# A change to a kernel

A Trainium2 kernel in raw Bass. Each change is traced through the code before it is run; then its result is given, and at the end why.

## The inputs

From the reference program:

~~~python
D_MODEL = 1024
BATCH = 1
SEQ = 1024
DEPTH = 2
DEC_BATCH = 8
DEC_SEQ = 4
PAST_LEN = 1024
PAGE_SIZE = 128
HEAD_DIM = 128
N_MEM = 256
ML_HEADS = 4
ML_W = ML_HEADS * HEAD_DIM
ML_CHUNK = 128
GM_GROUPS = 4
GM_GW = 128
GM_W = GM_GROUPS * GM_GW
GM_CHUNK = 128
AT_HEADS = 8
AT_KV_HEADS = 2
AT_W = AT_HEADS * HEAD_DIM
KV_W = AT_KV_HEADS * HEAD_DIM
IDX_HEADS = 8
IDX_DIM = 64
TOPK_MAX = 256
Q_BLOCK = 128
XA_HEADS = 4
XA_W = XA_HEADS * HEAD_DIM
ROPE_THETA = 500000.0
ROPE_FRAC = 4
NORM_EPS = 1e-6
N_EVEN = (DEPTH + 1) // 2
N_ODD = DEPTH // 2
EVEN_SPLITS = (ML_W, ML_W, ML_W, ML_W, ML_HEADS, ML_HEADS, ML_W,
               GM_W, GM_W, GM_W,
               XA_W, XA_W)
ODD_SPLITS = (AT_W, KV_W, KV_W, AT_W,
              IDX_HEADS * IDX_DIM, IDX_HEADS, IDX_DIM,
              XA_W, XA_W)
EVEN_IN = sum(EVEN_SPLITS)
ODD_IN = sum(ODD_SPLITS)
EVEN_OUT = ML_W + GM_W + XA_W
ODD_OUT = AT_W + XA_W
kernel_name = 'hybrid_mlstm_gmlp_dsa_decoder_step'
~~~

The reference program's inputs, by name, type and shape:

~~~text
x_prompt: float32 [1, 1024, 1024]
x_sample: float32 [8, 4, 1024]
state_mlstm_C: float32 [1, 8, 4, 128, 128]
state_mlstm_n: float32 [1, 8, 4, 128]
state_mlstm_m: float32 [1, 8, 4]
cache_attn_k: float32 [1, 80, 128, 2, 128]
cache_attn_v: float32 [1, 80, 128, 2, 128]
cache_idx_k: float32 [1, 80, 128, 64]
cache_mem_k: float32 [2, 8, 256, 4, 128]
cache_mem_v: float32 [2, 8, 256, 4, 128]
page_table: int32 [8, 8]
mem_prompt: float32 [1, 256, 1024]
norm_even: float32 [1, 1024]
w_in_even: float32 [1, 1024, 5128]
b_if_even: float32 [1, 8]
mlstm_hnorm: float32 [1, 512]
gmlp_ln_g: float32 [1, 512]
gmlp_ln_b: float32 [1, 512]
gmlp_w: float32 [1, 4, 128, 128]
gmlp_b: float32 [1, 4, 128]
w_out_even: float32 [1, 1536, 1024]
norm_odd: float32 [1, 1024]
w_in_odd: float32 [1, 1024, 4168]
attn_qn: float32 [1, 128]
attn_kn: float32 [1, 128]
w_out_odd: float32 [1, 1536, 1024]
w_mem_kv: float32 [2, 1024, 1024]
mem_qn: float32 [2, 128]
mem_kn: float32 [2, 128]
~~~

## The kernel

This version passes the check below. Parts that the changes do not touch are left out, as marked.

~~~python
import concourse.bass as bass
from concourse import mybir
from contextlib import ExitStack
import numpy as np
F32 = mybir.dt.float32
F32R = mybir.dt.float32r
ALU = mybir.AluOpType
ACT = mybir.ActivationFunctionType
AX = mybir.AxisListType
P = 128
D = 1024
KC = D // P
SEQ = 1024
NB, NT = 8, 4
SMP = NB * NT
TOK = SEQ + SMP
TILES = SEQ // P
HD = 128
NH = 4
MEM = 256
MC = MEM // P
QH, KVH = 8, 2
IH, ID = 8, 64
# ... lines 24 to 30 left out
CW = 512
OUT_CHUNKS = 12
EARLY = 4
# ... lines 34 to 37 left out
class Stage:
# ... lines 39 to 44 left out
    def sb(self, name, shape, dt=F32):
        return self.ctx.enter_context(self.nc.sbuf_tensor(f"{self.name}_{name}", shape, dt))
    def ps(self, name, cols=512):
        return self.ctx.enter_context(self.nc.psum_tensor(f"{self.name}_{name}", [P, cols], F32))
    def sem(self, name, n=None):
        if n is not None:
            return [self.sem(f"{name}{i}") for i in range(n)]
        sem = self.ctx.enter_context(self.nc.semaphore(f"{self.name}_{name}"))
        self.nums.append(sem.num)
        return sem
# ... lines 55 to 67 left out
        for lo, hi in runs:
            self.nc.all_engine_barrier(sems_to_clear=range(lo, hi))
    def block(self, last=False):
# ... lines 71 to 74 left out
        self.eng, self.sem, self.base, self.n, self.per = eng, sem, 0, 0, 0
# ... lines 76 to 81 left out
def split(dve, link, x, hi, lo):
    link(dve.tensor_copy(hi, x))
    return dve.tensor_tensor(lo, x, hi, ALU.subtract)
def products(pe, out, terms):
    last = len(terms) - 1
    for k, ((xh, xl), (wh, wl)) in enumerate(terms):
        pe.matmul(out, xh, wh, start=(k == 0), stop=False)
        pe.matmul(out, xh, wl, start=False, stop=False)
        ins = pe.matmul(out, xl, wh, start=False, stop=(k == last))
# ... lines 91 to 100 left out
def other_constants(G, c, link):
# ... lines 102 to 129 left out
    select(G, link, c.head_row[:, :, :], [[1, NH], [0, P]], 0, -1, ALU.is_equal, 0.0)
# ... lines 131 to 136 left out
def bc(ap, axis, n):
    ap = ap.unsqueeze(axis)
    return ap.broadcast_to([n if i == axis else x for i, x in enumerate(ap.shape)])
def heads(ap, n=NH):
    return ap.rearrange("p (h d) -> p h d", h=n)
EARLY_SLICES = (4, 5, 6)
RAW_LOADS_EVEN = 20
def early_w(c, k):
    return c.scratch[:, D * (k + 1):D * (k + 2)]
# ... lines 146 to 158 stand in the diff
        yl = [s.sb(f"yT_lo{u}", [P, YC, P], F32R) for u in range(2)]
        xb = [s.sb(f"x{u}", [P, D]) for u in range(2)]
        x = lambda t: c.scratch[:, D * t:D * t + D] if t < 2 else xb[t % 2][0:rows_in(t), :]
# ... lines 162 to 174 stand in the diff
        def _(sp):
            def load_y(t):
                if t >= 3:
                    sp.wait_ge(tr, t - 2)
                sp.dma_start(yb[t % 2][0:rows_in(t), :], c.y_even[cols_in(t), :]).then_inc(y_in[t % 2], 16)
            def load_x(t):
                if t >= 4:
                    sp.wait_ge(stored[t % 2], 16 * (t // 2 - 1))
# ... lines 183 to 196 stand in the diff
                load_y(t)
                load_x(t)
        @block.gpsimd
        def _(pool):
            G = nc.gpsimd
# ... lines 202 to 213 stand in the diff
                v = c.ssq[:, t:t + 1]
                pool.wait_ge(sqd, t + 1)
# ... lines 216 to 219 left out
        def _(pe):
            T = nc.tensor
# ... lines 222 to 255 stand in the diff
            product(0, range(3, 4), split=True)
            product(1, range(4))
            for k in range(4, YC):
                product(0, range(k, k + 1), split=True)
                product(1, range(k, k + 1))
                if k == 8:
                    turned(2)
# ... lines 263 to 269 stand in the diff
                    T.transpose(c.banks[:, D * t + P * k:D * t + P * k + P], x(t)[:, P * k:P * k + P], c.ident[:, :])
            sample()
        @block.scalar
        def _(act):
            A = nc.scalar.activation
            def upper(t, parts=range(3)):
                u, rows = t % 2, rows_in(t)
                for j in parts:
                    if j == 0 and t:
                        act.wait_ge(tr, t)
                    if j == 0 and t >= 2:
                        act.wait_ge(mm, t - 1)
# ... lines 282 to 299 stand in the diff
                w_upper(k)
# ... lines 301 to 307 stand in the diff
                A(junk, x(t), ACT.Square, accum_out=c.ssq[:, t:t + 1]).then_inc(sqd, 1)
            for t in range(2, TILES):
                upper(t + 1)
                store(t)
            store(L)
            act.wait_ge(stored[0], 16 * 3)
            act.wait_ge(stored[1], 16 * 2)
        @block.vector
        def _(dve):
            V = nc.vector
            link = Link(dve, dch)
# ... lines 319 to 336 stand in the diff
                V.tensor_tensor(x(t), psO[t % 2][:, :], x(t), ALU.add).then_inc(add, 1)
            def scale(t):
# ... lines 339 to 347 stand in the diff
                w_lower(k)
            lower(2)
# ... lines 350 to 352 left out
            for t in range(2, TILES):
                lower(t + 1)
# ... lines 355 to 358 left out
            for j, e in enumerate(halves):
                dve.wait_ge(mm, T1 + j)
                link(V.tensor_tensor(x(L)[:, e], psO[0][SMP:2 * SMP, e], x(L)[:, e], ALU.add))
                V.tensor_tensor(x(L)[:, e], psO[0][0:SMP, e], x(L)[:, e], ALU.add).then_inc(add, 1)
FIRST_ODD = 3
def index_memory(c, L):
# ... lines 365 to 368 left out
    c.ids_in = L.pool_sem("table_in")
# ... lines 370 to 386 left out
def idle():
    while True:
        yield
def front0_plan():
# ... lines 391 to 403 left out
    for s in range(37, 53):
        plan[s].append("cached")
    for s in range(53, 62):
        plan[s].append("state")
    for s in range(61, 79):
        plan[s].append("chunk")
    for s in range(79, 92):
        plan[s].append("mlp")
    return plan
def layer0_front(nc, c, a, o):
    T1, L = TILES + 1, TILES
    COPY, SILU, SIGM = range(3)
# ... lines 416 to 422 stand in the diff
    cols_in = lambda t: slice(P * t, P * t + rows_in(t))
    V1 = HD + 1
# ... lines 425 to 431 stand in the diff
        gates = s.sb("gates", [P, TOK])
        S, X = s.sb("scratch", [P, 7232]), c.scratch
        BF = mybir.dt.bfloat16
        x = [S[:, D * u:D * u + D] for u in range(2)]
# ... lines 436 to 439 left out
        wm = [X[:, 2048 + 512 * r:2560 + 512 * r] for r in range(WM)]
# ... lines 441 to 465 left out
        before, fade = s.sb("m_before", [NH, 16]), s.sb("fade", [NH, 16])
# ... lines 467 to 488 left out
        gw, gwT = (S[:, at:at + 512].rearrange("p (g t) -> p g t", g=NH) for at in (3072, 6672))
        lg, lb = S[:, 5648:6160], S[:, 6160:6672]
        y0 = S[:, 3584:5120]
        ws, bs, bss = s.sb("ws", [SMP, NH, SMP]), s.sb("bs", [P, NH]), s.sb("bss", [SMP, NH])
        stats, mv = ([s.sb(f"{n}{u}", [P, w]) for u in range(2)] for n, w in (("stats", 6), ("mv", 2)))
        psD = [s.ps(f"acc{u}") for u in range(2)]
# ... lines 495 to 501 stand in the diff
        sqd, rsd, xn, xt, xe, pch, dch = (s.sem(n) for n in ("ssq", "rstd_made", "xn", "transposed", "xT_split",
                                                             "pool_chain", "dve_chain"))
        mem_in, kg_in, wm_in, kst = s.sem("mem_in"), s.sem("key_gammas_and_w_if_in"), s.sem("w_mem_in", WM), s.sem("keys_stored")
# ... lines 505 to 520 left out
        vones, ltr, lqe, lke, lsc, zz, zex, ptd, lmm, vwd, nd, up, cd, gt, hd_, hsd, ssd, hrs, lyd = (s.sem(n) for n in (
# ... lines 522 to 529 left out
        cleared, gwt, gwr, gva, grs, gcen, gvd, gmx, gyd = (s.sem(n) for n in (
# ... lines 531 to 536 left out
        def part(n):
            return sum(kind(i) != COPY for i in range(0, n + 1, T1))
        def evacuated(n):
            of = sum(by_dve(i) == by_dve(n) for i in range(n + 1))
            return (ev_v, of) if by_dve(n) else (ev_a, of)
# ... lines 542 to 568 left out
        def _(sp):
# ... lines 570 to 807 left out
            def load_gu(i):
                t = tile_at(i)
                last = late_gate(i)
# ... lines 811 to 814 left out
                sp.wait_ge(*stored_by(unit_of(E_U if last else E_GB, t)))
                sp.dma_start(u_of(i)[0:rows_in(t), :], c.h_even[cols_in(t), E_U:E_U + CW]).then_inc(gu_in[2 if last else i % 2], 16)
                if not last:
                    sp.dma_start(gg[i % 2][0:rows_in(t), :], c.h_even[cols_in(t), E_GB:E_GB + CW]).then_inc(gu_in[i % 2], 16)
            def store_m(i):
                t = tile_at(i)
                sp.wait_ge(gyd, T1 - 1 if i == T1 - 3 else i + 1)
                done = gst[i % 2] if i < T1 - 1 else c.y_last
                sp.dma_start(c.y_even[cols_in(t), CW:2 * CW], u_of(i)[0:rows_in(t), :]).then_inc(done, 16)
            def loads_mlp():
# ... lines 825 to 838 left out
                for i in range(T1 + 1):
# ... lines 840 to 848 left out
                    if i == 5:
# ... lines 850 to 853 left out
                        sp.dma_start(y0, c.y_even[cols_in(0), :]).then_inc(y0_in, 16)
                    yield
            def dense(n):
# ... lines 857 to 859 left out
                at, t = ORDER[chunk][0], TILE[j]
                sp.wait_ge(*evacuated(n))
# ... lines 862 to 868 stand in the diff
            sp.wait_ge(mystored[0], 16 * 5)
            sp.wait_ge(C0_st[0], 32)
# ... lines 871 to 875 left out
        def _(pool):
            G = nc.gpsimd
            link = Link(pool, pch)
            def load_w(n):
                if n >= RAW:
                    pool.wait_ge(split_d, n - RAW + 1)
                chunk, kk = divmod(n, KC)
                pool.dma_start(raw[n % RAW][:, :], a["w_even"][ORDER[chunk][0] // CW, :, CW * kk:CW * kk + CW]).then_inc(w_in[n % RAW], 16)
# ... lines 884 to 892 left out
            made = Link(pool, c.made)
# ... lines 894 to 979 left out
            def state():
                pool.wait_ge(vmix, NB)
                G.memset(v[1][:, :, HD:V1], 1.0).then_inc(vones, 1)
                for _ in range(7):
                    yield
                gates_of(0)
                yield
                yield
            def chunk():
                for i in range(T1):
                    if i:
                        gates_of(i)
                    squares_of(i)
                    yield
                    rstd_of(i)
                    yield
            def mlp():
# ... lines 997 to 1017 left out
            follow(plan, UNITS, dense, norm=rstds(), keys=keys(), gates=idle(), rows=idle(), mem=squares_mem(), turn=idle(),
                   cached=squares_cached(), state=state(), chunk=chunk(), mlp=mlp())
        @block.tensor
        def _(pe):
# ... lines 1022 to 1165 left out
            def cacheds():
# ... lines 1167 to 1226 left out
            def state():
# ... lines 1228 to 1307 left out
            def chunk():
                turned_qk(1)
                yield
                chunk_scores(1)
                yield
                for i in range(1, T1):
                    chunk_mix(i)
                    if i + 1 < T1:
                        turned_qk(i + 1)
                    yield
                    chunk_update(i)
                    if i + 1 < T1:
                        chunk_scores(i + 1)
                    yield
            def mlp():
# ... lines 1323 to 1331 left out
                def mixed(i):
# ... lines 1333 to 1340 left out
                    ins.then_inc(gmx, 1)
                for i in range(T1 - 1):
                    mixed(i)
                    if i == T1 - 2:
# ... lines 1345 to 1347 left out
                        for j in range(OUT_CHUNKS):
                            T.transpose(c.banks[:, P * j:P * j + P], y0[:, P * j:P * j + P], c.ident[:, :])
# ... lines 1350 to 1353 left out
            follow(plan, UNITS, dense, norm=norms(), keys=keys(), gates=gate_rows(), rows=idle(), mem=mems(), turn=turn(),
                   cached=cacheds(), state=state(), chunk=chunk(), mlp=mlp())
        @block.scalar
# ... lines 1357 to 1362 stand in the diff
                    act.wait_ge(*stored_by(n - ST))
                if in_parts(n):
                    ins = A(st[n % ST][0:SMP, :], psD[n % 2][SMP:2 * SMP, :], ACT.Copy)
                    if kind(n) == COPY:
                        ins.then_inc(tanhs, 1)
                        return
                    ins.then_inc(parts, 1)
                    act.wait_ge(whole, part(n))
                if by_dve(n):
                    A(st[n % ST][0:rows, :], psD[n % 2][0:rows, :], ACT.Tanh).then_inc(tanhs, 1)
                else:
                    A(st[n % ST][0:rows, :], psD[n % 2][0:rows, :], ACT.Copy).then_inc(ev_a, 1)
# ... lines 1375 to 1382 left out
            def w_upper(n):
                act.wait_ge(w_in[n % RAW], 16 * (n // RAW + 1))
                A(wh[:, n, :], raw[n % RAW][:, :], ACT.Copy).then_inc(upper, 1)
            def x_upper(j):
                act.wait_ge(xt, j + 1)
                for h in range(2):
                    rows = rows_in(TILE[j])
                    A(xh[:, 4 * h:4 * h + 4, cols_in(TILE[j])], heads(psB[:, 512 * h:512 * h + 512])[:, :, 0:rows], ACT.Copy).then_inc(upper, 1)
# ... lines 1391 to 1489 left out
            def cacheds():
                front(TILES)
                yield
                for n in range(NB):
                    act.wait_ge(ktr, 2 * n + 1)
                    if n == 0:
                        act.wait_ge(od, TILES)
                    A(ckT[:, :, 0:P], heads(psC[:, 0:512]), ACT.Copy, scale=qn2[:, 0:1]).then_inc(kca, 1)
                    yield
                exps(TILES)
                for _ in range(7):
                    yield
            def state():
                act.wait_ge(ltr, 1)
                A(sqT, psB[:, 0:P], ACT.Copy).then_inc(lqe, 1)
                yield
                act.wait_ge(zz, 1)
                A(sZ, sZ, ACT.Exp).then_inc(zex, 1)
                yield
                for _ in range(5):
                    yield
                act.wait_ge(it2, NH)
                A(sT, psB[:, 512:512 + P], ACT.Copy).then_inc(itc, 1)
                yield
                act.wait_ge(it3, 1)
                for h in range(NH):
                    ins = A(num[0:SMP, h, 0:HD], psB[0:SMP, P * h:P * h + P], ACT.Copy, scale=col(L, W_, h))
                ins.then_inc(ind, 1)
                yield
# ... lines 1519 to 1534 left out
            def chunk():
                queries_of(1)
                yield
                exps_of(1)
                yield
                for i in range(1, T1):
                    inter_of(i)
                    if i + 1 < T1:
                        queries_of(i + 1)
                    yield
# ... lines 1545 to 1552 stand in the diff
            link = Link(dve, dch)
            def slice_w(n):
                chunk, r, from_ = n // KC, n % RING, raw[n % RAW]
                dve.wait_ge(w_in[n % RAW], 16 * (n // RAW + 1))
                if n >= RING:
                    was, kk = divmod(n - RING, KC)
                    if kk < KC // 2:
                        dve.wait_ge(freed, KC // 2 * was + kk + 1)
                    else:
                        dve.wait_ge(mm, T1 * (was + 1))
                if ORDER[chunk][1] != COPY:
                    link(V.tensor_scalar(wh[:, r, :], from_[:, :], 0.5, None, ALU.mult))
                    V.scalar_tensor_tensor(wl[:, r, :], from_[:, :], 0.5, wh[:, r, :], ALU.mult, ALU.subtract).then_inc(split_d, 1)
# ... lines 1566 to 1571 stand in the diff
                    acc = psD[n % 2][0:SMP, :]
                    dve.wait_ge(parts, part(n))
                    V.tensor_tensor(acc, acc, st[n % ST][0:SMP, :], ALU.add).then_inc(whole, 1)
                if chunk + 1 < len(ORDER):
# ... lines 1576 to 1581 left out
                if by_dve(n):
                    dve.wait_ge(tanhs, evacuated(n)[1])
                    y = st[n % ST][0:rows, :]
                    if kind(n) == COPY:
                        V.tensor_tensor(y, y, psD[n % 2][0:SMP, :], ALU.add).then_inc(ev_v, 1)
                    elif kind(n) == SILU:
                        V.scalar_tensor_tensor(y, y, 1.0, psD[n % 2][0:rows, :], ALU.add, ALU.mult).then_inc(ev_v, 1)
                    else:
                        V.tensor_scalar(y, y, 1.0, 0.5, ALU.add, ALU.mult).then_inc(ev_v, 1)
            def norms():
# ... lines 1592 to 1596 left out
                def w_lower(n):
                    dve.wait_ge(upper, n + 1 + 2 * (n >= RAW))
                    V.tensor_tensor(wl[:, n, :], raw[n % RAW][:, :], wh[:, n, :], ALU.subtract).then_inc(split_d, 1)
                def x_lower(j):
                    t = TILE[j]
                    for h in range(2):
                        k4, from_ = slice(4 * h, 4 * h + 4), heads(psB[:, 512 * h:512 * h + 512])[:, :, 0:rows_in(t)]
                        dve.wait_ge(upper, RAW + 1 + h if j == 0 else KC + 3 + h)
# ... lines 1605 to 1773 left out
            def cacheds():
                sums(TILES)
                dve.wait_ge(qe, T1)
                dve.wait_ge(ystored[1], 16 * 4)
                dve.wait_ge(qt, TILES)
                for g in range(NH):
                    ins = V.tensor_tensor(qTm[:, g, :, :], bc(qTs[:, g, :], 1, NB), c.seq_cols[:, :, :], ALU.mult)
                ins.then_inc(masked, 1)
                yield
                for n in range(NB):
                    dve.wait_ge(ktr, 2 * n + 2)
                    if n == 0:
                        dve.wait_ge(od, TILES)
                    V.tensor_scalar(ckT[:, :, P:2 * P], heads(psC[:, 512:1024]), qn2[:, 0:1], None, ALU.mult).then_inc(kcd, 1)
                    if n == 1:
                        each_rstd()
                    yield
                maxima(TILES)
                dve.wait_ge(ex, T1)
                V.reciprocal(rows_tot[:, :], rows_tot[:, :]).then_inc(rcp, 1)
                dve.wait_ge(rcp, T1)
                V.tensor_scalar(pr[:, 0:MEM], pr[:, 0:MEM], rows_tot[:, :], None, ALU.mult).then_inc(pn, 1)
                yield
                dve.wait_ge(pt, T1)
                for j in range(MC):
                    V.tensor_tensor(pTm[j], bc(heads(psC[:, P * j:P * j + P]), 2, NB), bc(c.seq_cols[:, :, :], 1, NH), ALU.mult).then_inc(pm, 1)
                for _ in range(5):
                    yield
                gated_rows()
                yield
# ... lines 1804 to 1842 left out
            def state():
# ... lines 1844 to 1923 left out
            def chunk():
                keys_of(1)
                yield
                V.memset(C, 0.0).then_inc(cd, 1)
                exponents(1)
                mean_squares(0)
                weights(1)
                yield
                for i in range(1, T1):
                    y_of(i - 1)
                    values(i)
                    total(i)
                    h_of(i)
                    if i + 1 < T1:
                        keys_of(i + 1)
                    yield
                    if i + 1 < T1:
                        exponents(i + 1)
                    mean_squares(i)
                    state_of(i)
                    if i + 1 < T1:
                        weights(i + 1)
                    yield
            def norm(i):
# ... lines 1948 to 1952 left out
                V.tensor_scalar(y[0:rows, :], y[0:rows, :], mv[u][0:rows, 0:1], mv[u][0:rows, 1:2],
                                ALU.subtract, ALU.mult).then_inc(gcen, 1)
            def mixed(i):
                u, rows = i % 2, rows_in(TILE[i])
                dve.wait_ge(gmx, i + 1)
# ... lines 1958 to 1963 left out
            def gated(i):
                u, rows = i % 2, rows_in(TILE[i])
                gate = st[(UNITS - T1 + i) % ST] if late_gate(i) else gg[u]
                V.tensor_tensor(u_of(i)[0:rows, :], u_of(i)[0:rows, :], gate[0:rows, :], ALU.mult).then_inc(gyd, 1)
            def mlp():
# ... lines 1969 to 1973 left out
                V.tensor_tensor(gwT, heads(psA[:, 0:512]), bc(c.causal[:, :], 1, NH), ALU.mult).then_inc(gwr, 1)
                dve.wait_ge(ws_in, 40 * 16)
                V.tensor_tensor(ws[:, :, :], ws[:, :, :], bc(c.causal[0:SMP, 0:SMP], 1, NH), ALU.mult).then_inc(gwr, 1)
                norm(1)
                yield
                for i in range(T1):
                    if i == T1 - 2:
                        mixed(T1 - 2)
                        dve.wait_ge(*evacuated(UNITS - 2))
                        gated(T1 - 2)
                        mixed(T1 - 1)
                    if 0 < i < T1 - 1:
                        mixed(i - 1)
                        gated(i - 1)
# ... lines 1988 to 1995 stand in the diff
def front_plan():
    UNITS = 8 * (TILES + 1)
# ... lines 1998 to 2024 left out
def layer1_front(nc, c, a, o):
    T1, B, FIRST, K, N = TILES + 1, TILES, TOPK // P, TOPK, PAST + NT
    ORDER = ((3, False), (4, False), (7, True), (0, False), (1, False), (2, False), (5, True), (6, True))
    WK, RING, RAW, ST, PAGED = IH + ID, 12, 4, 3, 3
    UNITS = len(ORDER) * T1
# ... lines 2030 to 2042 left out
    cols_in = lambda t: slice(P * t, P * t + rows_in(t))
    plan, amid = front_plan()
    with Stage(nc, "front") as s:
        xh, xl = s.sb("xT_hi", [P, KC, TOK + SMP], F32R), s.sb("xT_lo", [P, KC, TOK], F32R)
        wh, wl = (s.sb(n, [P, RING, CW], F32R) for n in ("w_hi", "w_lo"))
        raw = c.raw
        st = [s.sb(f"st{r}", [P, CW]) for r in range(ST)]
# ... lines 2050 to 2097 left out
        psD = [s.ps(f"acc{u}") for u in range(2)]
# ... lines 2099 to 2101 left out
        split_d, freed, mm, ev_a, ev_v, tanhs, stored = (
            s.sem("weights_split"), s.sem("slices_free"), s.sem("products"), s.sem("evacuated_by_act"),
            s.sem("evacuated_by_dve"), s.sem("tanhs"), s.sem("stored", ST))
# ... lines 2105 to 2125 left out
        xhi, whi = s.sem("first_xT_upper"), s.sem("first_weights_upper")
# ... lines 2127 to 2140 left out
        def part(n):
            return sum(ORDER[m // T1][1] for m in range(2 * T1 - 2, n + 1, T1))
        def evacuated(n):
            of = sum(by_dve(m) == by_dve(n) for m in range(n + 1))
            return (ev_v, of) if by_dve(n) else (ev_a, of)
# ... lines 2146 to 2306 left out
        def _(pool):
            G = nc.gpsimd
            link, link2 = Link(pool, pch), Link(pool, pch2)
            def load_w(q):
                if q >= RAW:
                    pool.wait_ge(split_d, q - RAW + 1)
                chunk, k = divmod(q, KC)
                pool.dma_start(raw[q % RAW][:, :], a["w_odd"][ORDER[chunk][0], :, CW * k:CW * k + CW]).then_inc(c.raw_in[q % RAW], 16)
# ... lines 2315 to 2329 left out
            def rstds():
# ... lines 2331 to 2334 left out
                for t in range(2, T1):
# ... lines 2336 to 2339 left out
                    link(G.tensor_tensor(v, v, c.eps[0:rows, 0:1], ALU.add))
                    G.tensor_tensor(r, v, c.half[0:rows, 0:1], ALU.pow).then_inc(rsd, 1)
                    yield
                yield
            def rotates():
                for t in range(T1):
                    rows, u = rows_in(t), t % 2
                    pool.wait_ge(*evacuated(t))
                    pool.wait_ge(wkd, t + 1)
                    pool.wait_ge(rope_in, 32)
# ... lines 2350 to 2437 left out
            follow(plan, UNITS, dense, amid, norm=rstds(), prep=rotates(), smp=doubles(), index=blocks(), find=idle(), mem=squares_mem(),
                   cached=squares_cached(), qk=heads_ready(), copy=idle(), cached_copy=idle(), decide=idle())
        @block.tensor
        def _(pe):
            T = nc.tensor
            def half(n, side):
# ... lines 2444 to 2461 left out
                for k in range(KC // 2 * side, KC // 2 * side + KC // 2):
# ... lines 2463 to 2471 left out
                    else:
                        T.matmul(out[0:rows, :], xh[:, k, to], wh[:, r, :], start=(k == 0), stop=False, skip_group_check=True)
                        T.matmul(out[0:rows, :], xh[:, k, to], wl[:, r, :], start=False, stop=False, skip_group_check=True)
                        ins = T.matmul(out[0:rows, :], xl[:, k, to], wh[:, r, :], start=False, stop=(k == KC - 1),
                                       skip_group_check=True)
# ... lines 2477 to 2612 left out
            def cacheds():
# ... lines 2614 to 2672 left out
        def _(act):
# ... lines 2674 to 2722 left out
            def w_upper(q):
                from_, there = slice_in(q)
                act.wait_ge(*there)
                A(wh[:, q, :], from_, ACT.Copy).then_inc(whi, 1)
# ... lines 2727 to 2857 left out
            def cacheds():
                front(TILES)
                yield
                act.wait_ge(qn_in, 16)
                for b in range(NB):
                    act.wait_ge(ktr, 2 * b + 1)
                    if b == 0:
                        act.wait_ge(od, TILES)
                    A(ckT[:, :, 0:P], heads(psC[:, 0:512]), ACT.Copy, scale=qn[:, 0:1]).then_inc(kca, 1)
                    yield
                for _ in range(7):
                    yield
# ... lines 2870 to 2973 left out
                def w_lower(q):
                    dve.wait_ge(whi, q + 1 + (q >= KC // 2))
                    V.tensor_tensor(wl[:, q, :], slice_in(q)[0], wh[:, q, :], ALU.subtract).then_inc(split_d, 1)
# ... lines 2977 to 3311 left out
def layer1_back(nc, c, a, o):
    T1, L, B = TILES + 1, TILES, TILES
    SC = HD ** -0.5
    QK, H10, N = (QH + KVH) * HD, QH + KVH, PAST + NT
    JOBS, UNITS, KRING, TRING, RAW = QH * B, 16, 4, 6, 4
# ... lines 3317 to 3320 left out
    cols_in = lambda t: slice(P * t, P * t + rows_in(t))
    block_of = lambda g: g // QH
    width = lambda g: (block_of(g) + 1) * P
    halves = lambda g: [(k, min(512, width(g) - k)) for k in range(0, width(g), 512)]
# ... lines 3325 to 3331 left out
    with Stage(nc, "back") as s:
        with Stage(nc, "back_first") as first:
            G = first.sb("smp", [P, 2 * OUT_CHUNKS * D])
            F = first.sb("scratch", [P, 7168])
        wh, wl = (s.sb(n, [P, OUT_CHUNKS, D], F32R) for n in ("w_hi", "w_lo"))
# ... lines 3337 to 3369 left out
        yh, yl = ([t[:, at:at + 1536].rearrange("p (k q) -> p k q", q=P) for t in yt] for at in (0, 1536))
        psS, psX = s.ps("s", 1024), s.ps("x", 1024)
        psT, psO = c.banks[:, 0:1024], c.banks[:, 1024:2048]
# ... lines 3373 to 3379 left out
        made, vst, outs = s.sem("made"), s.sem("v_stored"), s.sem("outs")
        g_in, stored = s.sem("gate_in", 2), s.sem("y_stored", 2)
# ... lines 3382 to 3389 left out
        y_in, x_in, ytr, yhi, ylo, mm, add, fin = (s.sem("y_in", 2), s.sem("x_in", 2), s.sem("y_transposed"), s.sem("upper"), s.sem("lower"),
                                                   s.sem("products"), s.sem("sums_added"), s.sem("out_stored", 2))
# ... lines 3392 to 3529 left out
            def load_x(j):
                t, u = TILE[j], j % 2
                if j >= 2:
                    sp.wait_ge(fin[u], 16 * (j // 2))
                sp.dma_start(x[u][0:rows_in(t), :], x_rows(t)).then_inc(x_in[u], 16)
# ... lines 3535 to 3642 left out
        def _(pe):
# ... lines 3644 to 3670 left out
            def smp_scores(m):
# ... lines 3672 to 3676 left out
                for n in range(KVH):
                    for q in range(4):
                        u, e = 4 * m + q, slice(32 * q, 32 * q + 32)
                        ins = T.matmul(bankY[e, :], qz[:, n, seq_of(u), e], skT[u % TRING][:, n, :], start=(n == 0), stop=(n == 1),
                                       skip_group_check=True)
# ... lines 3682 to 3792 left out
            def product(j):
                rows, u = rows_in(TILE[j]), j % 2
                acc = (psS, psO)[u]
# ... lines 3796 to 3802 left out
                for k in range(0 if j == T1 - 1 else OUT_CHUNKS):
                    for e in HALVES:
                        if j == 0:
                            T.matmul(acc[0:2 * SMP, e], yh[0][:, k, 0:2 * SMP], wh[:, k, e], start=(k == 0), stop=False, skip_group_check=True)
                            ins = T.matmul(acc[0:2 * SMP, e], yh[0][:, k, 0:2 * SMP], wl[:, k, e], start=False, stop=(k == OUT_CHUNKS - 1),
                                           skip_group_check=True)
# ... lines 3809 to 3811 left out
                        ins = T.matmul(acc[0:rows, e], yl[u][:, k, 0:rows], wh[:, k, e], start=False, stop=(k == OUT_CHUNKS - 1),
                                       skip_group_check=True)
# ... lines 3814 to 3833 left out
        def _(act):
# ... lines 3835 to 3925 left out
            def upper(j):
                u, rows = j % 2, rows_in(TILE[j])
                if j >= 2:
                    act.wait_ge(mm, j - 1)
                for m, bank in enumerate((psT[:, 0:512], bankX, bankY)):
                    act.wait_ge(ytr, 3 * j + m + 1)
                    A(yh[u][:, 4 * m:4 * m + 4, 0:rows], heads(bank)[:, :, 0:rows], ACT.Copy).then_inc(yhi, 1)
# ... lines 3933 to 3942 left out
        def _(dve):
            V = nc.vector
            link = Link(dve, dch)
            def preps():
                for todo in STEPS:
                    for p, step in todo:
# ... lines 3949 to 3957 left out
                        if step == 2:
                            dve.wait_ge(rsd, 1)
                            link(V.tensor_tensor(y, y, bc(ssq[u][0:rows, :], 2, HD), ALU.mult))
                            for lo, hi, j, n in ((0, QH * HD, 0, QH), (QH * HD, QK, 1, KVH)):
                                part = heads(qk[u][0:rows, lo:hi], n)
# ... lines 3963 to 4073 left out
            def lower(j):
                u, rows = j % 2, rows_in(TILE[j])
                for m, bank in enumerate((psT[:, 0:512], bankX, bankY)):
                    dve.wait_ge(yhi, 3 * j + m + 1)
                    to = yl[u][:, 4 * m:4 * m + 4, 0:rows] if j else yh[0][:, 4 * m:4 * m + 4, SMP:2 * SMP]
                    V.tensor_tensor(to, heads(bank)[:, :, 0:rows], yh[u][:, 4 * m:4 * m + 4, 0:rows], ALU.subtract).then_inc(ylo, 1)
# ... lines 4080 to 4107 left out
def decoder(nc, a, o, stop=99):
    c = Names()
    with Stage(nc, "all") as st, nc.allow_non_contiguous_dma(reason="columns of a few hundred elements"):
# ... lines 4111 to 4123 left out
        keysT1, vals1 = st.sb("mem_keysT1", [P, NH, MEM]), st.sb("mem_vals1", [P, MC, NH * HD])
# ... lines 4125 to 4127 left out
        c.y_even = nc.dram_tensor("y_even", [TOK, 1536], F32).ap()
        c.y_odd = nc.dram_tensor("y_odd", [TOK, 1536], F32).ap()
        c.bias_rows = nc.dram_tensor("bias_rows", [SMP, 8, PAST + NT], F32).ap()
        c.x1 = nc.dram_tensor("x1", [TOK, D], F32).ap()
        X = st
        c.scratch = X.sb("scratch", [P, 5120])
        c.raw = [X.sb(f"w{u}", [P, CW])[:, :] for u in range(4)]
        c.ssq, c.rstd = X.sb("ssq", [P, 2]), X.sb("rstd", [P, 2])
        c.lowest, c.over = X.sb("lowest", [P, 7]), X.sb("over", [P, 7])
        S, H = c.scratch, QH + KVH
# ... lines 4138 to 4141 left out
        c.qk_ssq = [S[:, 5024 + H * u:5024 + H * u + H] for u in range(2)]
        c.key_page = lambda r, p: c.raw[2 * r + p // 2][:, 256 * (p % 2):256 * (p % 2) + 256]
        c.banks = X.ps("banks", 2048)
# ... lines 4145 to 4161 stand in the diff
            layer1_front(nc, c, a, o)
            if stop < 8: return
            layer1_back(nc, c, a, o)
def laid_out(inputs):
    f = {n: np.ascontiguousarray(v) for n, v in inputs.items()}
    def chunks(w, columns):
        k = w.reshape(KC, P, -1).transpose(1, 0, 2)
        return np.ascontiguousarray(np.stack([k[:, :, q:q + CW] for q in columns]).reshape(len(columns), P, KC * CW))
# ... lines 4170 to 4206 left out
~~~

## The check

Each version is built for the chip and then run in the instruction-level simulator with its race detector on. The run must end, and the outputs must be finite and agree with the reference within bounds. A version can fail by a data race, a semaphore race, a deadlock, NaN or inf, wrong values, a read of memory that it has not written, or a refusal by the build. The simulator fills memory that was never written with NaN and refuses most reads of bytes that still belong to an earlier tile.

## Change 1, to the kernel above

~~~diff
--- before.py
+++ after.py
@@ -146,13 +146,21 @@
 def early_slice(c, q):
     at = 3584 + CW * (q - EARLY_SLICES[0])
     return c.scratch[:, at:at + CW]
+def next_w(c, part, k):
+    ring = c.ring[part]
+    at = 2 * k - 2 if k else NEXT_SLOT
+    return ring[:, at:at + 2, :].rearrange("p r n -> p (r n)")
+def next_y(c, part, j):
+    return heads(c.ring[part][:, NEXT_SLOT + 2 + j, :])
+RING_EVEN, NEXT_SLOT, IN_RING = 12, 8, 5
 def out_project(nc, c, a):
     T1, L, YC, LATE = TILES + 1, TILES, OUT_CHUNKS, 4
     rows_in = lambda t: P if t < TILES else SMP
     cols_in = lambda t: slice(P * t, P * t + rows_in(t))
     halves = (slice(0, 512), slice(512, 1024))
     with Stage(nc, "out0") as s:
-        wh, wl = (s.sb(n, [P, YC, D], F32R) for n in ("w_hi", "w_lo"))
+        rest = [s.sb(n, [P, YC - IN_RING, D], F32R) for n in ("w_hi", "w_lo")]
+        last = s.sb("last_gate", [P, CW])
         late = [s.sb(f"w{u}", [P, D]) for u in range(LATE)]
         yb = [s.sb(f"y{u}", [P, YC * P]) for u in range(2)]
         yh = [s.sb(f"yT_hi{u}", [P, YC, P], F32R) for u in range(2)]
@@ -162,13 +170,20 @@
         gam, junk = c.scratch[:, 2048:3072], c.scratch[:, 3072:3584].bitcast(mybir.dt.bfloat16)
         w = lambda k: early_w(c, k) if k < EARLY else late[k % LATE][:, :]
         psT = c.banks[:, 0:512 * 3]
-        psO = [s.ps(f"acc{u}", D) for u in range(2)]
+        psO = [s.ps(f"acc{u}", D) for u in (1, 0)][::-1]
+        last_acc, last_y = psO[1][:, 512:1024], c.scratch[:, 512:1024]
         late_in = s.pool_sem("w_in", LATE)
         y_in, x_in, first_in, kept, stored = (s.sem(n, 2) for n in ("y_in", "x_in", "first_x_in", "first_x_stored", "x_stored"))
         tr, hi, lo, mm, add = (s.sem(n) for n in ("transposed", "upper", "lower", "products", "sums"))
         whi, pieces, gam_in, sqd, rsd, xn = (s.sem(n) for n in ("w_upper", "w_split", "gamma_in", "squares", "rstd_made", "x_normed"))
         pch, dch = s.sem("pool_chain"), s.sem("dve_chain")
+        ltd, lgd, lyd = s.sem("last_tanh"), s.sem("last_gate_made"), s.sem("last_y")
         block = s.block()
+        def w_part(part, k):
+            return next_w(c, part, k) if k < IN_RING else rest[part][:, k - IN_RING, :]
+        wh, wl = (lambda k: w_part(0, k)), (lambda k: w_part(1, k))
+        def y_part(part, t, k):
+            return next_y(c, part, k // 4)[:, k % 4, :] if t == 0 and k < 8 else (yh, yl)[part][t % 2][:, k, :]
         def w_there(k):
             return (c.early_in[k // 2], 32) if k < EARLY else (late_in[k % LATE], 16 * (k // LATE))
         @block.sync
@@ -183,14 +198,15 @@
                 src = a["x_sample"].rearrange("b t d -> (b t) d") if t == L else a["x_prompt"][0, cols_in(t), :]
                 sp.dma_start(x(t), src).then_inc((first_in if t < 2 else x_in)[t % 2], 16)
             load_y(1)
-            sp.wait_ge(c.y_last, 16)
-            load_x(0)
+            load_x(1)
+            sp.wait_ge(lyd, 1)
+            sp.dma_start(c.y_even[cols_in(TILES - 1), CW:2 * CW], last_y).then_inc(c.y_last, 16)
             load_y(2)
             load_x(2)
             load_x(3)
-            sp.wait_ge(pieces, 2)
-            load_x(1)
-            sp.wait_ge(pieces, 3)
+            sp.wait_ge(c.y_last, 16)
+            load_x(0)
+            sp.wait_ge(pieces, 1)
             sp.dma_start(gam, a["norm_odd"].to_broadcast([P, D])).then_inc(gam_in, 16)
             load_y(3)
             for t in range(4, T1):
@@ -202,12 +218,12 @@
             link = Link(pool, pch)
             for k in range(EARLY, YC):
                 if k >= EARLY + LATE:
-                    pool.wait_ge(pieces, k - LATE + 2)
+                    pool.wait_ge(pieces, k - LATE)
                 pool.dma_start(w(k), a["w_out_even"][:, k, :]).then_inc(late_in[k % LATE], 16)
             first = lambda q: a["w_odd"][FIRST_ODD, :, CW * q:CW * q + CW]
             for q in range(4):
                 pool.dma_start(c.raw[q][:, :], first(q)).then_inc(c.raw_in[q], 16)
-            pool.wait_ge(pieces, EARLY + 1)
+            pool.wait_ge(pieces, EARLY - 1)
             for q in EARLY_SLICES:
                 pool.dma_start(early_slice(c, q), first(q)).then_inc(c.early_slices_in, 16)
             for t in range(2):
@@ -222,34 +238,36 @@
             def turned(t):
                 rows = rows_in(t)
                 pe.wait_ge(y_in[t % 2], 16 * ((t + 1) // 2))
-                pe.wait_ge(lo, 3 * t)
+                pe.wait_ge(lo, 3 * t - 2)
                 for k in range(YC):
                     ins = T.transpose(psT[:, P * k:P * k + rows], yb[t % 2][0:rows, P * k:P * k + P], c.ident[0:rows, 0:rows])
                 ins.then_inc(tr, 1)
             def product(t, ks, split=False):
                 u = t % 2
                 for k in ks:
+                    if k == 0 and t == 1:
+                        pe.wait_ge(lgd, 1)
                     if k == 0 and t >= 2:
                         pe.wait_ge(add, t - 1)
-                    if k % 4 == 0:
-                        pe.wait_ge(lo, 3 * t + k // 4 + 1)
-                    for n, e in enumerate(halves):
-                        if split:
-                            pe.wait_ge(pieces, k + 2 if k else n + 1)
+                    if k % 4 == 0 and (t or k >= 8):
+                        pe.wait_ge(lo, 3 * t + k // 4 - 1)
+                    for e in halves:
+                        if split and k:
+                            pe.wait_ge(pieces, k)
                         out = psO[u][:, e]
-                        T.matmul(out, yh[u][:, k, :], wh[:, k, e], start=(k == 0), stop=False, skip_group_check=True)
-                        T.matmul(out, yh[u][:, k, :], wl[:, k, e], start=False, stop=False, skip_group_check=True)
-                        ins = T.matmul(out, yl[u][:, k, :], wh[:, k, e], start=False, stop=(k == YC - 1), skip_group_check=True)
+                        T.matmul(out, y_part(0, t, k), wh(k)[:, e], start=(k == 0), stop=False, skip_group_check=True)
+                        T.matmul(out, y_part(0, t, k), wl(k)[:, e], start=False, stop=False, skip_group_check=True)
+                        ins = T.matmul(out, y_part(1, t, k), wh(k)[:, e], start=False, stop=(k == YC - 1), skip_group_check=True)
                     if k == YC - 1:
                         ins.then_inc(mm, 1)
             def sample():
                 pe.wait_ge(add, T1 - 2)
-                pe.wait_ge(lo, 3 * T1)
+                pe.wait_ge(lo, 3 * T1 - 2)
                 for e in halves:
                     out = psO[L % 2][0:2 * SMP, e]
                     for k in range(YC):
-                        T.matmul(out, yh[L % 2][:, k, 0:2 * SMP], wh[:, k, e], start=(k == 0), stop=False)
-                        ins = T.matmul(out, yh[L % 2][:, k, 0:2 * SMP], wl[:, k, e], start=False, stop=(k == YC - 1))
+                        T.matmul(out, yh[L % 2][:, k, 0:2 * SMP], wh(k)[:, e], start=(k == 0), stop=False)
+                        ins = T.matmul(out, yh[L % 2][:, k, 0:2 * SMP], wl(k)[:, e], start=False, stop=(k == YC - 1))
                     ins.then_inc(mm, 1)
             product(0, range(3), split=True)
             turned(1)
@@ -263,7 +281,7 @@
             for t in range(2, TILES):
                 turned(t + 1)
                 product(t, range(YC))
-            pe.wait_ge(lo, 3 * T1)
+            pe.wait_ge(lo, 3 * T1 - 2)
             for t in range(2):
                 pe.wait_ge(xn, t + 1)
                 for k in range(KC):
@@ -282,18 +300,15 @@
                     A(yh[u][:, 4 * j:4 * j + 4, 0:rows], heads(psT[:, 512 * j:512 * j + 512])[:, :, 0:rows], ACT.Copy).then_inc(hi, 1)
             def w_upper(k):
                 act.wait_ge(*w_there(k))
-                if k == 0:
-                    for e in halves:
-                        A(wh[:, k, e], w(k)[:, e], ACT.Copy).then_inc(whi, 1)
-                    return
-                A(wh[:, k, :], w(k), ACT.Copy).then_inc(whi, 1)
+                A(wh(k), w(k), ACT.Copy).then_inc(whi, 1)
             def store(t):
                 act.wait_ge(add, t + 1 + (t == L))
                 done = kept[t] if t < 2 else stored[t % 2] if t < TILES - 1 else c.x1_last
                 act.dma_start(c.x1[cols_in(t), :], x(t)).then_inc(done, 16)
-            for k in range(EARLY):
-                if k < 3:
-                    upper(0, range(k, k + 1))
+            w_upper(1)
+            A(last[:, :], last_acc, ACT.Tanh).then_inc(ltd, 1)
+            upper(0, range(2, 3))
+            for k in range(2, EARLY):
                 w_upper(k)
             upper(1)
             for k in range(EARLY, YC):
@@ -301,7 +316,7 @@
             upper(2)
             store(0)
             store(1)
-            act.wait_ge(pieces, 4)
+            act.wait_ge(pieces, 2)
             for t in range(2):
                 if t:
                     act.wait_ge(sqd, 1)
@@ -319,18 +334,13 @@
             def lower(t, parts=range(3)):
                 u, rows = t % 2, rows_in(t)
                 for j in parts:
-                    dve.wait_ge(hi, 3 * t + j + 1)
+                    dve.wait_ge(hi, 3 * t + j - 1)
                     to = yl[u][:, 4 * j:4 * j + 4, 0:rows] if rows == P else yh[u][:, 4 * j:4 * j + 4, SMP:2 * SMP]
                     V.tensor_tensor(to, heads(psT[:, 512 * j:512 * j + 512])[:, :, 0:rows], yh[u][:, 4 * j:4 * j + 4, 0:rows],
                                     ALU.subtract).then_inc(lo, 1)
             def w_lower(k):
-                if k == 0:
-                    for n, e in enumerate(halves):
-                        dve.wait_ge(whi, n + 1)
-                        V.tensor_tensor(wl[:, k, e], w(k)[:, e], wh[:, k, e], ALU.subtract).then_inc(pieces, 1)
-                    return
-                dve.wait_ge(whi, k + 2)
-                V.tensor_tensor(wl[:, k, :], w(k), wh[:, k, :], ALU.subtract).then_inc(pieces, 1)
+                dve.wait_ge(whi, k)
+                V.tensor_tensor(wl(k), w(k), wh(k), ALU.subtract).then_inc(pieces, 1)
             def sums(t):
                 dve.wait_ge(mm, t + 1)
                 dve.wait_ge(*((first_in[t], 16) if t < 2 else (x_in[t % 2], 16 * (t // 2))))
@@ -339,9 +349,13 @@
                 dve.wait_ge(kept[t], 16)
                 dve.wait_ge(rsd, t + 1)
                 V.scalar_tensor_tensor(x(t), x(t), c.rstd[:, t:t + 1], gam, ALU.mult, ALU.mult).then_inc(xn, 1)
-            for k in range(EARLY):
-                if k < 3:
-                    lower(0, range(k, k + 1))
+            w_lower(1)
+            dve.wait_ge(ltd, 1)
+            V.scalar_tensor_tensor(last[:, :], last[:, :], 1.0, last_acc, ALU.add, ALU.mult).then_inc(lgd, 1)
+            lower(0, range(2, 3))
+            dve.wait_ge(lgd, 1)
+            V.tensor_tensor(last_y, last_y, last[:, :], ALU.mult).then_inc(lyd, 1)
+            for k in range(2, EARLY):
                 w_lower(k)
             lower(1)
             for k in range(EARLY, YC):
@@ -416,7 +430,7 @@
     ORDER = ((E_XQ, COPY), (E_GX, SILU), (E_Q, COPY), (E_K, COPY), (E_V, COPY), (E_O, SIGM), (E_GA, SILU), (E_VB, COPY),
              (E_U, COPY), (E_GB, SILU))
     AT = {col: chunk for chunk, (col, _) in enumerate(ORDER)}
-    RING, RAW, ST, WM = 12, 4, 3, 4
+    RING, RAW, ST, WM = RING_EVEN, 4, 3, 4
     UNITS = len(ORDER) * T1
     TILE = [L] + list(range(L))
     rows_in = lambda t: P if t < TILES else SMP
@@ -425,7 +439,7 @@
     plan = front0_plan()
     with Stage(nc, "layer0") as s:
         xh, xl = s.sb("xT_hi", [P, KC, TOK + SMP], F32R), s.sb("xT_lo", [P, KC, TOK], F32R)
-        wh, wl = (s.sb(n, [P, RING, CW], F32R) for n in ("w_hi", "w_lo"))
+        wh, wl = c.ring
         raw = c.raw
         st = [s.sb(f"st{r}", [P, CW]) for r in range(ST)]
         wif = s.sb("w_if", [P, 2, KC, 36], F32R)
@@ -495,7 +509,7 @@
         psA, psB, psC = s.ps("a", 1024), c.banks[:, 0:1024], c.banks[:, 1024:2048]
         w_in, split_d, freed, mm, ev_a, ev_v, tanhs, stored = (
             c.raw_in, s.sem("weights_split"), s.sem("slices_free"), s.sem("products"), s.sem("evacuated_by_act"),
-            s.sem("evacuated_by_dve"), s.sem("tanhs"), s.sem("stored", ST))
+            s.sem("evacuated_by_dve"), s.sem("tanhs_then_next_upper"), s.sem("stored", ST))
         parts, whole = s.sem("sample_parts"), s.sem("sample_whole")
         x_in, gam_in = s.sem("x_in", 2), s.sem("gamma_in")
         upper = s.sem("first_upper")
@@ -862,7 +876,6 @@
                 sp.dma_start(c.h_even[cols_in(t), at:at + CW], st[n % ST][0:rows_in(t), :]).then_inc(stored[n % ST], 16)
             follow(plan, UNITS, dense, norm=loads_norm(), keys=loads_keys(), gates=idle(), rows=loads_rows(), mem=loads_mem(),
                    turn=idle(), cached=loads_cached(), state=loads_state(), chunk=loads_chunk(), mlp=loads_mlp())
-            store_m(T1 - 1)
             for n in range(UNITS - ST, UNITS - 1):
                 sp.wait_ge(*stored_by(n))
             sp.wait_ge(outs, 16 * 6)
@@ -1357,6 +1370,8 @@
         def _(act):
             A = nc.scalar.activation
             def dense(n):
+                if n == UNITS - 1:
+                    return
                 rows = rows_in(TILE[n % T1])
                 act.wait_ge(mm, n + 1)
                 if n >= ST:
@@ -1545,8 +1560,19 @@
                     if i + 1 < T1:
                         exps_of(i + 1)
                     yield
+            def next_uppers():
+                for _ in range(10):
+                    yield
+                act.wait_ge(mm, T1 * (len(ORDER) - 1))
+                act.wait_ge(c.early_in[0], 32)
+                A(next_w(c, 0, 0), early_w(c, 0), ACT.Copy).then_inc(tanhs, 1)
+                act.wait_ge(gmx, T1)
+                for j in range(2):
+                    A(next_y(c, 0, j), heads(c.banks[:, 512 * j:512 * j + 512]), ACT.Copy).then_inc(tanhs, 1)
+                while True:
+                    yield
             follow(plan, UNITS, dense, norm=squares(), keys=keys(), gates=idle(), rows=rows(), mem=mems(), turn=turn(),
-                   cached=cacheds(), state=state(), chunk=chunk(), mlp=idle())
+                   cached=cacheds(), state=state(), chunk=chunk(), mlp=next_uppers())
         @block.vector
         def _(dve):
             V = nc.vector
@@ -1566,6 +1592,8 @@
                 else:
                     split(V, link, from_[:, :], wh[:, r, :], wl[:, r, :]).then_inc(split_d, 1)
             def dense(n):
+                if n == UNITS - 1:
+                    return
                 chunk, j = divmod(n, T1)
                 rows = rows_in(TILE[j])
                 if in_parts(n) and kind(n) != COPY:
@@ -1988,8 +2016,12 @@
                     if i + 2 < T1:
                         norm(i + 2)
                     yield
-                dve.wait_ge(*evacuated(UNITS - 1))
-                gated(T1 - 1)
+                tanhs_of_units = evacuated(UNITS - 1)[1] - 1
+                dve.wait_ge(tanhs, tanhs_of_units + 1)
+                V.tensor_tensor(next_w(c, 1, 0), early_w(c, 0), next_w(c, 0, 0), ALU.subtract)
+                for j in range(2):
+                    dve.wait_ge(tanhs, tanhs_of_units + 2 + j)
+                    V.tensor_tensor(next_y(c, 1, j), heads(c.banks[:, 512 * j:512 * j + 512]), next_y(c, 0, j), ALU.subtract)
                 yield
             follow(plan, UNITS, dense, norm=norms(), keys=keys(), gates=gate_rows(), rows=rows(), mem=mems(), turn=turn(),
                    cached=cacheds(), state=state(), chunk=chunk(), mlp=mlp())
@@ -4145,17 +4177,19 @@
         c.raw_in, c.early_in = X.pool_sem("raw_in", 4), X.pool_sem("early_w_in", EARLY // 2)
         c.early_slices_in, c.x1_last, c.y_last = X.pool_sem("early_slices_in"), X.sem("x1_then_k_last"), X.sem("y_even_then_gate_last")
         c.k_last, c.gate_last = c.x1_last, c.y_last
-        with Stage(nc, "even") as E:
-            c.neg_sj = E.sb("neg_sj", [P, P])
-            c.neg_smp = E.sb("neg_smp", [SMP, SMP])
-            c.head_row = E.sb("head_row", [NH, NH, P])
-            c.causal = E.sb("causal", [P, P])
-            c.made = st.sem("made")
-            c.keysT = [E.sb("mem_keysT0", [P, NH, MEM]), keysT1]
-            c.vals = [E.sb("mem_vals0", [P, MC, NH * HD]), vals1]
-            layer0_front(nc, c, a, o)
-            if stop < 6: return
-        out_project(nc, c, a)
+        with Stage(nc, "ring") as W:
+            c.ring = [W.sb(n, [P, RING_EVEN, CW], F32R) for n in ("w_hi", "w_lo")]
+            with Stage(nc, "even") as E:
+                c.neg_sj = E.sb("neg_sj", [P, P])
+                c.neg_smp = E.sb("neg_smp", [SMP, SMP])
+                c.head_row = E.sb("head_row", [NH, NH, P])
+                c.causal = E.sb("causal", [P, P])
+                c.made = st.sem("made")
+                c.keysT = [E.sb("mem_keysT0", [P, NH, MEM]), keysT1]
+                c.vals = [E.sb("mem_vals0", [P, MC, NH * HD]), vals1]
+                layer0_front(nc, c, a, o)
+                if stop < 6: return
+            out_project(nc, c, a)
         if stop < 7: return
         with Stage(nc, "odd") as L:
             index_memory(c, L)
~~~

### Trace

1. Hunks in order.
- `next_w`, `next_y`: views of `c.ring`; `RING_EVEN`=12, `NEXT_SLOT`=8, `IN_RING`=5.
- `out_project`: `wh`, `wl` become `rest` [P,7,D] plus ring slots; new `last`.
- `psO` allocated in order 1, 0; `last_acc`=`psO[1][:,512:1024]`, `last_y`=`scratch[:,512:1024]`; semaphores `ltd`, `lgd`, `lyd`.
- SP: `load_x(1)` first, store of `last_y`, waits on `pieces` lowered.
- Pool, PE, ACT, DVE: counts on `pieces`, `whi` lowered by 2 against the old k+2; `hi`, `lo` lowered by 2; last gate computed here.
- `layer0_front`: `wh, wl = c.ring`; `store_m(T1-1)` removed; ACT and DVE skip unit UNITS-1; `next_uppers` and its DVE lowers added.
- `decoder`: stage "ring" spans both stages.

2. Ring slots. `next_w`: k=0 gives slots 8,9; k=1 gives 0,1; k=2 gives 2,3; k=3 gives 4,5; k=4 gives 6,7. `next_y` j=0,1 gives slots 10,11. UNITS=90, weight slices n=0..79, slot n%12. Chunk 9 (n=72..79) holds slots 0..7; chunk 8 (64..71) holds 4..11. Are slots 8..11 free when ACT writes them? `act.wait_ge(mm, T1*(len(ORDER)-1))` = 81 covers chunk 8's products. DVE's writes to `ring[1]` follow through `tanhs`. Slots 0..7 are overwritten only in the next stage. Disjoint.

3. `pieces` and `whi`. Old: k=0 gave two increments, so k finished at k+2. New: k=1..11 finish at k. ACT order is `w_upper` 1,2,3,4..; DVE waits `whi>=k`, PE waits `pieces>=k` for k>0. Pool: k=8 reuses `late[0]` of k=4, waits `pieces>=4`; k=11 waits 7. `EARLY-1`=3 frees `early_w` 0..3 region for the early slices (3584..5120 overlaps `early_w(2)`, `early_w(3)`). `gam` 2048:3072 is `early_w(1)`: `pieces>=1`. `junk` 3072:3584 is `early_w(2)`: `pieces>=2`. All map by minus 2.

4. `hi` and `lo`. Tile 0 now gives one increment (j=2), so (t,j) finishes at 3t+j-1: (0,2)=1, (1,0)=2, (8,2)=25=3*9-2. `turned(1)` waits `lo>=1`: banks 0,1 were read in the previous stage, bank 2 by `lower(0)`. `product` at t=0,k=8 waits 1; t=1,k=0 waits 2; t=7,k=8 waits 22. Consistent.

5. `load_x(1)` with no wait writes `scratch[1024:2048]`=`early_w(0)`, last read in the previous stage by ACT and DVE; the block boundary lines are left out, as for every cross-stage hand-over. `load_x(0)` overwrites 0:1024, including `last_y`, behind `c.y_last>=16`, now raised by the new store, which waits `lyd`. The old code had the same guard, which fits `u_of(8)` living in that range; its definition is left out. With `store_m(T1-1)` removed, `c.y_last` receives only this one 16 up to the end of `out_project`.

6. Who reads the `y_even` rows of tile 7? `load_y(7)` is issued by SP after `sp.wait_ge(c.y_last,16)`. Ordered. Earlier loads of tiles 1..3 touch other rows.

7. Deadlock check on the new waits. ACT: `w_upper(1)` needs `early_in[0]`, Tanh needs nothing. DVE: `w_lower(1)`, `ltd`, `lower(0)` needing `hi>=1`, `lgd`. PE `product(1)` waits `lgd`, raised independently of PE. In the front stage, tanh counts: `evacuated(89)[1]-1` counts DVE-evacuated units without unit 89 (kind SILU, taken as `by_dve`), so +1, +2, +3 are the three new copies. In plan, "mlp" has 13 steps (79..91); `next_uppers` fires at the eleventh, step 89, waiting `gmx>=9`. Units 81..88 by DVE also raise `tanhs`; unit 88's Tanh must precede the copies for DVE's `tanhs` count. If step s follows `dense(s-1)`, step 89 comes after `dense(88)`. `follow` is left out. `gmx>=9` depends on PE `mixed(7)` and transposes; line 1350 onward is left out. DVE's last mixed steps need `evacuated(88)`, already issued on DVE. No cycle is visible.

8. PSUM collisions in the front stage: ACT reads bank j, then DVE reads bank j after `tanhs` +2+j; DVE on bank 0 may overlap ACT on bank 1, different banks. In `out_project`: ACT reads `last_acc` then DVE after `ltd`; PE writes `psO[1]` after `lgd`. `product(0)` writes `psO[0]`, other banks.

9. Who writes `last_acc` before ACT's Tanh reads it? Unit 89 was accumulated into `psD[89%2]`=`psD[1]`, tensor `layer0_acc1`, freed when the stage closes. PSUM has 8 banks: `c.banks` 4, then `psD[0]` one, `psD[1]` one, `psA` two, if lines 2-wise allocation is in order: banks 4, 5, 6-7. In `out_project`, the comprehension allocates `acc1` first (banks 4,5), then `acc0` (6,7); after reversal `psO[1]`=`acc1`. So `psO[1][:,512:1024]` is bank 5, the same physical bytes as `psD[1]`. The addresses line up under a bump allocator, so the values are right physically.

10. Under the name `out0_acc1`, however, nothing writes those bytes before `A(last[:, :], last_acc, ACT.Tanh)`. The first write to `psO[1]` is `product(1, range(4))`, which waits `lgd`, raised after the read. The bytes were last written as `layer0_acc1`. The check states that the simulator refuses most reads of bytes that still belong to an earlier tile. The other hand-overs (`c.banks`, `c.scratch`, `c.ring`) use tensors that span both stages; this one alone crosses through a new allocation. The read is ACT's second instruction of the stage and happens on every schedule.

11. Same-engine neighbours. DVE front stage: the three subtracts carry no increment and write disjoint slots. DVE `last` read after write is covered by `dve.wait_ge(lgd,1)`. ACT's Tanh writes `last`, untouched by `w_upper(1)`.

12. Operands. `scalar_tensor_tensor` has one PSUM input, as in the front's SILU line. F32R views via `rearrange("p r n -> p (r n)")` over two adjacent slots are contiguous. `c.ring` is 48 KiB, previously inside layer 0; in `out_project` weights go from 96 KiB to 56+48+2, a growth of 10 KiB. Visible total: 106 + late 16 + yb 12 + yh/yl 24 + xb 8 + scratch 20 + raw 8 + keys and values 8 = 202 KiB plus constants left out. The Trainium skill's SBUF page gives about 208 KiB usable. Six KiB remains for unseen constants, so a space refusal is possible but cannot be summed.

13. Weighing. Counts map cleanly and no race or cycle shows. A build refusal for space is possible and would come first, but rests on lines left out. The read of `last_acc` through a tensor that never wrote it is certain once the run reaches `out_project`. The forecast is a refused read of bytes still owned by `layer0_acc1`.

Verdict before the run: it reads memory that it has not written, or goes out of bounds (chance of passing: 25 in 100).

### Result

The version read memory that it had not written, or went out of bounds.

~~~text
RuntimeError: Attempt to read data for psum tensor out0_acc1 (id: 5) accessed memory that's potentially conflicting with
  - layer0_acc1 (line 48, 
~~~

## Trying a fix

Steps 9 and 10 found this: `last_acc` is columns 512 to 1024 of `out0_acc1` (id 5), whose bytes `layer0_acc1` wrote; the message is cut after "line 48, ". The accumulator must be one tensor spanning both stages, as `c.banks` and `c.ring` already are.

~~~diff
--- before.py
+++ after.py
@@ -171,5 +171,5 @@
         w = lambda k: early_w(c, k) if k < EARLY else late[k % LATE][:, :]
         psT = c.banks[:, 0:512 * 3]
-        psO = [s.ps(f"acc{u}", D) for u in (1, 0)][::-1]
+        psO = [s.ps("acc0", D), c.acc]
         last_acc, last_y = psO[1][:, 512:1024], c.scratch[:, 512:1024]
         late_in = s.pool_sem("w_in", LATE)
@@ -506,5 +506,5 @@
         ws, bs, bss = s.sb("ws", [SMP, NH, SMP]), s.sb("bs", [P, NH]), s.sb("bss", [SMP, NH])
         stats, mv = ([s.sb(f"{n}{u}", [P, w]) for u in range(2)] for n, w in (("stats", 6), ("mv", 2)))
-        psD = [s.ps(f"acc{u}") for u in range(2)]
+        psD = [c.acc[:, CW * u:CW * u + CW] for u in range(2)]
         psA, psB, psC = s.ps("a", 1024), c.banks[:, 0:1024], c.banks[:, 1024:2048]
         w_in, split_d, freed, mm, ev_a, ev_v, tanhs, stored = (
@@ -4180,4 +4180,5 @@
         with Stage(nc, "ring") as W:
             c.ring = [W.sb(n, [P, RING_EVEN, CW], F32R) for n in ("w_hi", "w_lo")]
+            c.acc = W.ps("acc", D)
             with Stage(nc, "even") as E:
                 c.neg_sj = E.sb("neg_sj", [P, P])
~~~

Unit 89 now writes columns 512 to 1024 of `c.acc`, and `last_acc` reads that same live tensor. PSUM still totals 8 banks: `c.banks` 4, `c.acc` 2, and 2 for `psA` or `psO[0]`. `lgd` still holds back `product(1)`. The risk is a left-out use of `psD` that needs a tensor rather than a view, or a later fault in the handed-over tile 7 or SBUF space; passing looks likelier than not. Chance of passing: 83 in 100.

The patched version failed with a data race.

~~~text
RaceCondition: Single-core race (core 0)
WRITE(front_tmi) without proper synchronization with prior op READ(out0_x1) that updates all_x1_then_k_last to 16, but this WRITE only waited on all_x1_then_k_last >= 0. The prior op is SDMA packets on HWDGE queue of Activation (qActDynamicHW) engines 0,1,2,3,4,5,6,7,8,9,10,11,12,13,14,15 (#7 on engine 0).
Prior Instruction I-7898 : ACT DMACopy wait:S[out0_sums]>=8 out=[dt.float32@x1_set+917504:[[1024, 128], [1, 1024]]] in=[dt.float32@out0_x1_set:[[1024, 128], [1, 1024]]] queue=qActDynamicHW mode=Copy oob_is_err=True cce_op=AluOpType.bypass single_packet=False ant_dge_precooked=True  update:S[all_x1_then_k_last]+=16
[cut]
~~~

### A second try, on top of the first

The first fault is gone, and one it hid now shows. `store(7)` and `store(L)` read `out0_x1` and `out0_x0` and each add 16 to `c.x1_last`. ACT's closing waits cover only `stored`, so both reads may outlive the stage; `front_tmi` is then written with `all_x1_then_k_last` known only to be at least 0. The arrays before `xb` grow from 148 KiB to 158 KiB, counted from the start of the ring: 48 ring, 56 `rest`, 2 `last`, 52 others. That moves `out0_x1` from 152 to 162 KiB, likely onto `front_tmi`; `rest` and `last` set it off. Both reads must end before the stage's memory is reused. A wait for 32 at ACT's end does so for any layout. The message is cut after instruction I-7898.

~~~diff
--- before.py
+++ after.py
@@ -326,4 +326,5 @@
                 store(t)
             store(L)
+            act.wait_ge(c.x1_last, 16 * 2)
             act.wait_ge(stored[0], 16 * 3)
             act.wait_ge(stored[1], 16 * 2)
~~~

The message puts `store(7)` at count 16, so `store(L)` brings 32, and both are issued by ACT before the wait; it can be met. The stage's end then orders all later writes after both reads, as it does for `stored`. Increments and later counts are unchanged. A further fault in the odd layer, hidden so far, is possible, but its own allocations are as before, so passing is likely. Chance of passing: 87 in 100.

The patched version passed the check.

The last run confirms that the patched version passes in the simulator; it was not run on a chip. The wait cures the race by holding ACT's end of `out_project` until both `x1` stores are done, more order than the writer of `front_tmi` needs, and gives up their overlap with the next stage. That the stage's end carries this order onward rests on left-out lines. The doubt over SBUF space, in step 12 and again in the first try, was already settled by the first run, which got through the build and into the simulator.

## Why change 1 failed

The first fault is decided by the check's rule that most reads of bytes that still belong to an earlier tile are refused. Before the change, unit 89 was evacuated inside its own stage, under the name it was written by.

The second is decided by a DMA rule: an engine, or a DMA packet on another ring, may write the bytes that a DMA reads only once it is ordered after that read, as here by a wait on that DMA's completion count; a later packet of the same ring is ordered after the read without it. The stores to `c.x1` of tiles 7 and 8 signal only `c.x1_last`, and the message shows that the write had waited for none of that count. Before the change nothing at ACT's end waited for it either; likely the bytes at the old place of `xb` had no early writer in `layer1_front`.

For the first fault, likely only the checker objects: the message names `layer0_acc1` as the overlap, which fits the intended aliasing, and nothing printed overwrites the bank in between. The chip case is not run.

The trace in hindsight. The forecast was right about the first fault, and steps 9 and 10 decided it. Step 13's finding of no race did not hold for the whole kernel: once the first fault was mended, the run met a race on the memory of `out0_x1`, reused in `layer1_front`. Step 12 summed the new layout but asked only whether it fits, not which stores still in flight read the arrays that it moves. Step 9's bank numbers assumed in-order allocation; the message confirms the overlap without naming banks. Steps 5 and 7 rested on left-out lines (`u_of`, `follow`, `by_dve`, the stage boundary); the patched version leaves those waits unchanged and passes in the simulator.

To carry over. When a change carries a PSUM result across a stage boundary, check that writer and reader use one tensor allocated in an enclosing stage; this check refuses to read the result through a fresh allocation that lands on the same bank. When a change moves arrays, check every DMA that may still read or write them when the stage ends, and what the next stage writes or reads at their new place.
